# A change to a kernel

A Trainium2 kernel in raw Bass. Each change is traced through the code before it is run; then its result is given, and at the end why.

## The inputs

From the reference program:

~~~python
D_MODEL = 1024
BATCH = 1
SEQ = 256
DEPTH = 2
DEC_BATCH = 1
DEC_SEQ = 64
PAST_LEN = 512
CHUNK = 64
POOL_WINDOWS = (2, 4, 8, 16)
N_POOL_GROUPS = len(POOL_WINDOWS)
POOL_GW = D_MODEL // N_POOL_GROUPS
POOL_BUF = max(POOL_WINDOWS) - 1
WINDOW = 128
N_BACK = WINDOW // CHUNK
HEAD_DIM = 64
N_HEADS = D_MODEL // HEAD_DIM
N_KV_HEADS = 4
GROUP = N_HEADS // N_KV_HEADS
D_FF = 7 * D_MODEL // 2
N_EXPERTS = 8
TOP_K = 2
PLE_DIM = 256
EPS = 1e-6
N_A = DEPTH // 2
N_B = DEPTH - N_A
N_DENSE = (DEPTH + 1) // 2
N_MOE = DEPTH // 2
NEG = -1e30
kernel_name = 'yoco_pool_swa_sink_stream_step'
_drawn_inputs = setup_inputs
def setup_inputs(seed: int = 0) -> dict:
    key = jax.random.key(seed)
    ks = iter(jax.random.split(key, 40))
    f32 = jnp.float32
    def nrm(shape, scale=1.0):
        return jax.random.normal(next(ks), shape, f32) * scale
    kv_buf = _kv_buf_len()
    kvw = N_KV_HEADS * HEAD_DIM
    qw = N_HEADS * HEAD_DIM
    return {
        'x_prompt': nrm((BATCH, SEQ, D_MODEL)),
        'x_sample': nrm((DEC_BATCH, DEC_SEQ, D_MODEL)),
        'state_pool': nrm((N_A, DEC_BATCH, POOL_BUF, D_MODEL)),
        'cache_k': nrm((DEC_BATCH, kv_buf, N_KV_HEADS, HEAD_DIM)),
        'cache_v': nrm((DEC_BATCH, kv_buf, N_KV_HEADS, HEAD_DIM)),
        'p_prompt': nrm((DEPTH, BATCH, SEQ, PLE_DIM)),
        'p_sample': nrm((DEPTH, DEC_BATCH, DEC_SEQ, PLE_DIM)),
        'g_mix': 1.0 + nrm((DEPTH, D_MODEL), 0.05),
        'g_ffn': 1.0 + nrm((DEPTH, D_MODEL), 0.05),
        'g_ple': 1.0 + nrm((DEPTH, D_MODEL), 0.05),
        'g_kv': 1.0 + nrm((D_MODEL,), 0.05),
        'g_final': 1.0 + nrm((D_MODEL,), 0.05),
        'w_pool': nrm((N_A, N_POOL_GROUPS, POOL_GW, POOL_GW), POOL_GW ** -0.5),
        'pool_scale': 1.0 + nrm((N_A, D_MODEL), 0.1),
        'w_q': nrm((N_B, D_MODEL, qw), D_MODEL ** -0.5),
        'b_q': nrm((N_B, qw), 0.02),
        'w_k': nrm((D_MODEL, kvw), D_MODEL ** -0.5),
        'b_k': nrm((kvw,), 0.02),
        'w_v': nrm((D_MODEL, kvw), D_MODEL ** -0.5),
        'b_v': nrm((kvw,), 0.02),
        'w_o': nrm((N_B, qw, D_MODEL), qw ** -0.5),
        'sinks': nrm((N_B, N_HEADS), 0.5),
        'w1_dense': nrm((N_DENSE, D_MODEL, D_FF), D_MODEL ** -0.5),
        'w3_dense': nrm((N_DENSE, D_MODEL, D_FF), D_MODEL ** -0.5),
        'w2_dense': nrm((N_DENSE, D_FF, D_MODEL), D_FF ** -0.5),
        'w_router': nrm((N_MOE, D_MODEL, N_EXPERTS), D_MODEL ** -0.5),
        'b_router': nrm((N_MOE, N_EXPERTS), 0.01),
        'w1_moe': nrm((N_MOE, N_EXPERTS, D_MODEL, D_FF), D_MODEL ** -0.5),
        'w3_moe': nrm((N_MOE, N_EXPERTS, D_MODEL, D_FF), D_MODEL ** -0.5),
        'w2_moe': nrm((N_MOE, N_EXPERTS, D_FF, D_MODEL), D_FF ** -0.5),
        'w_ple_proj': nrm((DEPTH, PLE_DIM, D_MODEL), PLE_DIM ** -0.5),
        'w_ple_gate': nrm((DEPTH, D_MODEL, D_MODEL), D_MODEL ** -0.5),
    }
def setup_inputs(seed=0):
    import zlib
    import numpy as np
    out = dict(_drawn_inputs(seed))
    spreads = {}
    factors = {'g_ple': 2.957, 'b_q': 8.0, 'b_k': 3.053, 'sinks': 34.518, 'b_router': 4.858, 'b_v': 2.674}
    for name, (base, spread) in spreads.items():
        noise = np.random.default_rng([zlib.crc32(name.encode()), seed]).standard_normal(out[name].shape)
        drawn = base * np.exp(spread * noise) if base else spread * noise
        out[name] = __import__('jax').numpy.asarray(drawn.astype(out[name].dtype))
    for name, factor in factors.items():
        out[name] = (out[name] * factor).astype(out[name].dtype)
    return out
~~~

## The kernel

This version passes the check below. Parts that the changes do not touch are left out, as marked.

~~~python
import concourse.bass as bass
from concourse import mybir
from contextlib import ExitStack
F32 = mybir.dt.float32
F32R = mybir.dt.float32r
BF16 = mybir.dt.bfloat16
I32 = mybir.dt.int32
U32 = mybir.dt.uint32
ALU = mybir.AluOpType
ACT = mybir.ActivationFunctionType
AX = mybir.AxisListType
P = 128
D, TP, TS = 1024, 256, 64
T = TP + TS
KC = D // P
FF = 3584
FC = FF // P
NE = 8
# ... lines 19 to 24 left out
G_MIX0, G_FFN0, G_PLE0, G_KV, G_MIX1, G_FFN1, G_PLE1, G_FIN, POOL_SC, B_Q, B_K, B_V = range(12)
# ... lines 26 to 28 left out
Q_UP = 1
# ... lines 30 to 35 left out
Q_O = Q_Q + 4
Q_EMB = Q_O + 4
# ... lines 38 to 56 left out
def build(nc, A):
    ctx = ExitStack()
    with ctx:
        def sb(name, shape, dt=F32):
            return ctx.enter_context(nc.sbuf_tensor("s_" + name, shape, dt))
        def sem(name):
            return ctx.enter_context(nc.semaphore(name))
        PS = ctx.enter_context(nc.psum_tensor("PS", [P, 8, 512], F32))
# ... lines 65 to 69 left out
        xT = sb("xT", [P, KC, T])
# ... lines 71 to 83 left out
        iota = sb("iota", [P, T])
# ... lines 85 to 95 left out
        rt = sb("rt", [P, 3, 4])
        oh = sb("oh", [P, 3, NE])
        gate = sb("gate", [P, 3, NE])
        eq = sb("eq", [P, 3, NE])
        sel = sb("sel", [P, 3, NE], BF16)
        posm = sb("posm", [P, 3, NE])
        tg = sb("tg", [P, 3, 5], BF16)
        gpart = sb("gpart", [P, 3, NE, 3], BF16)
        grest = sb("grest", [P, 3, NE])
        Pm = sb("Pm", [P, 3, P], BF16)
        PT = sb("PT", [P, T], F32R)
        sn, gs = sb("sn", [P, 2]), sb("gs", [P, 1])
        ix, ixn, ixs = sb("ix", [P, 1], U32), sb("ixn", [P, 1], U32), sb("ixs", [P, 1], U32)
# ... lines 109 to 111 left out
        cnt = sb("cnt", [1, 4])
# ... lines 113 to 117 left out
        Ah3, Al3 = view(Ah, 0, KC * T, KC), view(Al, 0, KC * T, KC)
# ... lines 119 to 151 left out
        x_loaded = [sem("x_loaded0"), sem("x_loaded1")]
        rows_loaded = [sem(f"rows_loaded{t}") for t in range(3)]
        g_loaded, ssq_ready, std3_ready, hrows_ready = sem("g_loaded"), sem("ssq_ready"), sem("std3_ready"), sem("hrows_ready")
        built, inv_ready, head_ready, bands, band_done = sem("built"), sem("inv_ready"), sem("head_ready"), sem("bands"), sem("band_done")
        vec_loaded, small_loaded, hist_loaded, p_loaded, cache_loaded = (sem(n) for n in (
            "vec_loaded", "small_loaded", "hist_loaded", "p_loaded", "cache_loaded"))
        raw_loaded = [sem(f"raw_loaded{s}") for s in range(NRAW)]
        pool_stored, kv_stored, y_stored = sem("pool_stored"), sem("kv_stored"), sem("y_stored")
        hi_ready, lo_ready, unit_done = sem("hi_ready"), sem("lo_ready"), sem("unit_done")
        slots_freed = sem("slots_freed")
        half_done, part_done, kv_left = sem("half_done"), sem("part_done"), sem("kv_left")
        consts, chain = sem("consts"), sem("chain")
        sq_ready, stat_done, std_ready, x_ready = sem("sq_ready"), sem("stat_done"), sem("std_ready"), sem("x_ready")
        sum_ready, sgr_ready, gm_ready, gsc_ready, kvs_ready, qs_ready = (sem(n) for n in ("sum_ready", "sgr_ready", "gm_ready", "gsc_ready", "kvs_ready", "qs_ready"))
        h_ready, hh_ready, hl_ready = sem("h_ready"), sem("hh_ready"), sem("hl_ready")
        ph_ready, pl_ready = sem("ph_ready"), sem("pl_ready")
        silu_done, gu_ready, gh_ready, gl_ready = sem("silu_done"), sem("gu_ready"), sem("gh_ready"), sem("gl_ready")
        eple_ready, sig_ready = sem("eple_ready"), sem("sig_ready")
        k_ready, vT_ready, vt_done, v_ready, q_ready = (sem(n) for n in ("k_ready", "vT_ready", "vt_done", "v_ready", "q_ready"))
        masked, crossed = sem("masked"), sem("crossed")
        score_done, max_ready, exp_done, p_ready = sem("score_done"), sem("max_ready"), sem("exp_done"), sem("p_ready")
        pT_done, pT_ready, pv_done, oh_ready, ol_ready = sem("pT_done"), sem("pT_ready"), sem("pv_done"), sem("oh_ready"), sem("ol_ready")
        lg_done, top_ready, gexp_ready, sel_ready, pos_done, routed = (sem(n) for n in (
            "lg_done", "top_ready", "gexp_ready", "sel_ready", "pos_done", "routed"))
        hrow_done, hrow_ready = sem("hrow_done"), sem("hrow_ready")
        ixs_ready, ixn_ready, empty_ready = sem("ixs_ready"), sem("ixn_ready"), sem("empty_ready")
        rows_stored, xrow_loaded, ix_ready, sn_ready, fetch_begun = sem("rows_stored"), sem("xrow_loaded"), sem("ix_ready"), sem("sn_ready"), sem("fetch_begun")
        msilu_done, gum_ready, t_done, th_ready, tl_ready = (sem(n) for n in ("msilu_done", "gum_ready", "t_done", "th_ready", "tl_ready"))
        P_ready, gath_done, xh_ready, xl_ready, slots_done, gs_ready = (sem(n) for n in (
# ... lines 181 to 186 stand in the diff
        block = ctx.enter_context(nc.Block())
        @block.sync
        def _(sp):
            def load(q, src, r=0):
                if q >= NRAW:
                    sp.wait_ge(lo_ready, r * NRAW + (q - NRAW + 1))
                if not isinstance(r, int):
                    sp.sem_inc(slots_freed, 1)
                sp.dma_start(raw[:, q % NRAW, :], src).then_inc(raw_loaded[q % NRAW], 16)
            def trunk(q):
                load(q, A["w_trunk"][q])
            def trunk_at(q, r):
                load(q, A["w_trunk"][bass.ds(r * NRAW + q, 1)].rearrange("a p n -> p (a n)"), r)
            def expert(e, n, r=0):
                load(Q_MOE + n, A["w_moe"][bass.ds(e * NU + n, 1)].rearrange("a p n -> p (a n)"), r)
            for t in range(3):
                r = TS if t == 2 else P
                sp.dma_start(xrows[0:r, t, :], A["x_rows"][P * t:P * t + r, :]).then_inc(rows_loaded[t], 16)
# ... lines 205 to 215 stand in the diff
            sp.dma_start(wr[:, :, :], A["w_router"].rearrange("(k p) n -> p k n", p=P)).then_inc(small_loaded, 16)
            sp.dma_start(pT[:, :].rearrange("p (k t) -> p k t", k=2), A["pT"][0].rearrange("(k p) t -> p k t", p=P)).then_inc(p_loaded, 16)
            with sp.Fori(0, 3) as i:
                for n in range(5, 11):
                    trunk_at(Q_UP + n, i)
            for q in range(Q_UP + 23, Q_DOWN + 2):
                trunk(q)
            with sp.Fori(0, 2) as i:
                for d in range(2, 8):
                    trunk_at(Q_DOWN + d, i)
            for q in range(Q_PROJ, Q_Q):
                trunk(q)
            sp.wait_ge(pl_ready, 1)
            sp.dma_start(pT[:, :].rearrange("p (k t) -> p k t", k=2), A["pT"][1].rearrange("(k p) t -> p k t", p=P)).then_inc(p_loaded, 16)
            for q in range(Q_Q, Q_MOE):
                trunk(q)
            sp.wait_ge(k_ready, 2)
            sp.wait_ge(v_ready, 2)
            sp.wait_ge(cache_loaded, 32)
            sp.dma_start(A["kT_prompt"].rearrange("(a p) t -> p a t", p=P), kTt[:, :, TP - 128:TP]).then_inc(kv_stored, 16)
            sp.dma_start(A["kT_sample"].rearrange("(a p) t -> p a t", p=P), kTt[:, :, TP + 64:TP + 192]).then_inc(kv_stored, 16)
            sp.dma_start(A["v_prompt"], vv[:, 1, :]).then_inc(kv_stored, 16)
            sp.dma_start(A["v_sample"][0:64], vv[64:128, 3, :]).then_inc(kv_stored, 16)
            sp.dma_start(A["v_sample"][64:128], vv[0:64, 2, :]).then_inc(kv_stored, 16)
            for n in range(NRAW):
                expert(0, n)
            for t in range(3):
                r = TS if t == 2 else P
                sp.wait_ge(hrow_ready, 2 * t + 2)
                sp.dma_start(rows_dram[P * t:P * t + r, :], hrow[0:r, t, :]).then_inc(rows_stored, 16)
            sp.wait_ge(xrow_loaded, 16)
            sp.wait_ge(routed, 1)
# ... lines 248 to 254 left out
            for n in range(NRAW, NU):
                expert(NE - 1, n, last)
                if n == NBACK - 4:
                    sp.wait_ge(y_summed, m * (16 * NE) + (64 + 16 * (NE - 1)))
                    for t in range(3):
                        r = TS if t == 2 else P
                        sp.dma_start(yback[0:r, t, :], y_dram[P * t:P * t + r, :]).then_inc(y_back, 16)
            for n in range(4):
                load(Q_MOE + NU + n, A["w_trunk"][Q_MOE + n], last)
            for t in range(3):
                r = TS if t == 2 else P
                sp.wait_ge(yfirst_ready, t + 1)
                sp.wait_ge(ysecond_ready, t + 1)
                sp.dma_start(A["y"][P * t:P * t + r, :], yrows[0:r, t, :]).then_inc(y_stored, 16)
            sp.wait_ge(pool_stored, 32)
            sp.wait_ge(kv_stored, 80)
            sp.wait_ge(y_stored, 48)
        NCONST = 13
        @block.gpsimd
        def _(pool):
            pool.memset(ones[:, :], 1.0).then_inc(consts, 1)
            pool.memset(eps[:, :], EPS).then_inc(consts, 1)
            pool.iota(iota_i[:, :], pattern=[[1, 16]], base=1, channel_multiplier=0).then_inc(consts, 1)
            pool.dma_start(hrows[TS:TS + HIST, 2, :], A["hist"]).then_inc(hist_loaded, 16)
# ... lines 279 to 318 left out
            pool.dma_start(A["pool_prompt"], hrows[P - HIST:P, 1, :]).then_inc(pool_stored, 16)
            pool.dma_start(A["pool_sample"], hrows[TS - HIST:TS, 2, :]).then_inc(pool_stored, 16)
            pool.wait_ge(unit_done, Q_PROJ + 1)
# ... lines 322 to 327 left out
            def gather_rows(count):
                pool.wait_ge(ix_ready, count)
                pool.sem_inc(fetch_begun, 1)
                pool.indirect_dma_start(xrow, None, rows_dram, bass.IndirectOffsetOnAxis(ix[:, 0:1], 0)).then_inc(xrow_loaded, 16)
            pool.wait_ge(gate_ready, 1)
            pool.tensor_copy(gpart[:, :, :, 0], gate[:, :, :]).then_inc(gpart_ready, 1)
            pool.wait_ge(gpart_ready, 1)
            pool.tensor_tensor(grest[:, :, :], gate[:, :, :], gpart[:, :, :, 0], ALU.subtract).then_inc(gpart_ready, 1)
            pool.wait_ge(gpart_ready, 2)
            pool.tensor_copy(gpart[:, :, :, 1], grest[:, :, :]).then_inc(gpart_ready, 1)
            pool.wait_ge(gpart_ready, 3)
            pool.tensor_tensor(gpart[:, :, :, 2], grest[:, :, :], gpart[:, :, :, 1], ALU.subtract).then_inc(gpart_ready, 1)
# ... lines 340 to 344 left out
            with pool.Fori(0, m * NE + (NE - 1)) as i:
# ... lines 346 to 350 left out
                pool.indirect_dma_start(y_dram, bass.IndirectOffsetOnAxis(ixs[:, 0:1], 0), yrow, None,
                                        compute_op=ALU.add).then_inc(y_summed, 16)
        @block.scalar
        def _(act):
# ... lines 355 to 358 left out
            def hi(q, r=0):
                act.wait_ge(raw_loaded[q % NRAW], r * 16 + 16 * (q // NRAW + 1))
                if q >= NSPL:
                    act.wait_ge(unit_done, r * NRAW + (q - NSPL + 1))
# ... lines 363 to 368 left out
            def squares(k, c0, c1):
                for c in range(c0, c1):
                    act.wait_ge(x_ready, KC * (k - 1) + c + 1)
                    nc.scalar.activation(squared(k)[:, c, :], xT[:, c, :], ACT.Square).then_inc(sq_ready, 1)
# ... lines 373 to 379 left out
            def weighted(g, k, c0, c1):
                out = hT if k == 4 else xw
                for c in range(c0, c1):
                    act.wait_ge(x_ready, KC * (k - 1) + c + 1)
                    nc.scalar.activation(out[:, c, :], xT[:, c, :], ACT.Copy, scale=vec[:, g, c:c + 1]).then_inc(h_ready, 1)
            def high_g(s, g, k, c0=0, c1=KC):
                for c in range(c0, c1):
                    act.wait_ge(x_ready, KC * (k - 1) + (c | (k == 1)) + 1)
                    nc.scalar.activation(operand(Ah, s, c), xT[:, c, :], ACT.Copy, scale=vec[:, g, c:c + 1]).then_inc(hh_ready, 1)
# ... lines 389 to 397 left out
            for c in range(KC):
                act.wait_ge(band_done, c + 1)
                nc.scalar.activation(Ah3[:, c, :], PS[:, c, 0:T], ACT.Copy).then_inc(hh_ready, 1)
# ... lines 401 to 497 left out
            act.dma_start(vv[:, 3, :], A["cache_v"]).then_inc(cache_loaded, 16)
# ... lines 499 to 531 left out
            def high_o(j):
                act.wait_ge(pv_done, j + 1)
                nc.scalar.activation(Ah3[:, j, :], PS[:, PVBANK[j % 2], 0:T], ACT.Copy).then_inc(oh_ready, 1)
# ... lines 535 to 562 left out
            for n in range(6):
# ... lines 564 to 568 left out
                if n == 3:
                    act.wait_ge(top_ready, 1)
                    nc.scalar.activation(rt[:, :, 1], rt[:, :, 0], ACT.Exp).then_inc(gexp_ready, 1)
# ... lines 572 to 583 left out
            def turn(at, last):
# ... lines 585 to 587 left out
                for n in range(NU):
                    kind, b = SEQ[n // 2]
                    if n % 2 and kind == "g":
                        act.wait_ge(unit_done, at(NU) + (Q_MOE + n + 1))
# ... lines 592 to 599 left out
                    if n == NU - 1:
                        act.wait_ge(unit_done, at(NU) + (Q_MOE + NU))
# ... lines 602 to 617 left out
        def _(pe):
            def mm(out, w, m, start, stop, **kw):
                return nc.tensor.matmul(out, w, m, start=start, stop=stop, **kw)
            def mm3(out, wh, wl, xh, xl, start, stop, **kw):
                mm(out, wh, xh, start, False, **kw)
                mm(out, wh, xl, False, False, **kw)
                return mm(out, wl, xh, False, stop, **kw)
            def unit(q, k, r=0):
                pe.wait_ge(lo_ready, r * NRAW + (q + 1))
                return (s[:, q % NSPL, :].rearrange("p (k n) -> p k n", k=k) for s in (Sh, Sl))
# ... lines 628 to 633 left out
            def norm(k):
                pe.wait_ge(sum_ready, k)
                mm(PS[:, STATB[k], 0:T], ones[:, :], squared(k)[:, 0, :], True, True).then_inc(stat_done, 1)
# ... lines 637 to 657 left out
            def pooled(g):
                wh, wl = unit(Q_POOL, KC)
                pe.wait_ge(hl_ready, 2 * g + 2)
                for c in (2 * g, 2 * g + 1):
                    o = P * (c % 2)
                    for i in (2 * g, 2 * g + 1):
                        last = mm3(PS[:, c, 0:T], wh[:, i, o:o + P], wl[:, i, o:o + P], Ah3[:, i, :], Al3[:, i, :], i == 2 * g, i == 2 * g + 1)
                    last.then_inc(unit_done if c == KC - 1 else part_done, 1)
# ... lines 666 to 672 left out
            def up_unit(j, r=0):
                wh, wl = unit(Q_UP + j, KC, r)
# ... lines 675 to 678 left out
                        pe.wait_ge(std_ready, 2)
                elif j % 2 == 0:
                    pe.wait_ge(gm_ready, r * 3 + b)
                else:
                    pe.wait_ge(gu_ready, r * 6 + (2 * b + 2))
                for f in range(2):
                    last = dense(PS[:, 4 * own + 2 * (j % 2) + f, 0:T], wh, wl, f, Ah3, Al3)
                last.then_inc(unit_done, 1)
# ... lines 687 to 694 stand in the diff
                            last = mm3(PS[:, bank + f, 0:T], wh[:, k, P * f:P * f + P], wl[:, k, P * f:P * f + P], operand(Ah, s, k), operand(Al, s, k),
                                       k == 0, k == KC - 1, skip_group_check=True)
# ... lines 697 to 704 stand in the diff
                for j in range(6):
                    up_unit(j, i)
            for j in range(24, 2 * NUP):
                up_unit(j)
            def down_unit(d, r=0):
                wh, wl = unit(Q_DOWN + d, 2, r)
                pe.wait_ge(gl_ready, r * 6 + (d + 1))
                o = GUOFF[d]
                gh, gl = view(Ah, o, 2 * T, 2), view(Al, o, 2 * T, 2)
                for c in range(KC):
                    if d == 0 and c == 4:
                        pe.wait_ge(gu_ready, 2 * NUP + 2)
                    for f in range(2):
                        last = mm3(PS[:, (c + 4) % 8, 0:T], wh[:, f, P * c:P * c + P], wl[:, f, P * c:P * c + P], gh[:, f, :], gl[:, f, :],
                                   d == 0 and f == 0, True, skip_group_check=True)
                    last.then_inc(unit_done if c == KC - 1 else part_done, 1)
# ... lines 721 to 725 left out
            def embed(layer, q, ns):
                wh, wl = unit(q, 2)
                pe.wait_ge(pl_ready, layer + 1)
                pAh, pAl = (view(x, PA[layer], 2 * T, 2) for x in (Ah, Al))
                for n in ns:
                    c = ORDS[layer][n]
                    bank = EBANK[n] if layer else c
                    if not layer:
                        pe.wait_ge(x_ready, KC + n + 1)
                    elif n < 6:
                        pe.wait_ge(hrow_ready, n + 1)
                    else:
                        pe.wait_ge(eple_ready, KC + n - 5)
                    for i in range(2):
                        last = mm3(PS[:, bank, 0:T], wh[:, i, P * c:P * c + P], wl[:, i, P * c:P * c + P], pAh[:, i, :], pAl[:, i, :], i == 0, i == 1)
                    last.then_inc(unit_done if n == KC - 1 else part_done, 1)
            def gate_phase(layer, k, s, q, r):
# ... lines 743 to 745 left out
                for u in range(4):
                    wh, wl = unit(q + 1 + u, KC, r)
                    for f in range(2):
# ... lines 749 to 755 left out
                        dense(PS[:, c, 0:T], wh, wl, f, Ah3, Al3, (hl_ready, KC * s)).then_inc(unit_done if f else half_done, 1)
# ... lines 757 to 779 left out
            def scores(j):
                a, b0 = j // 4, 2 * (j % 2)
                def part(b, half, c0, cols, q0, keys):
                    o = 64 * b
                    return mm(PS[64 * half:64 * half + 64, b0 + b, c0:c0 + cols], qT[o:o + 64, j, q0:q0 + 64],
                              kTt[o:o + 64, a, keys:keys + cols], True, True, skip_group_check=True)
# ... lines 786 to 803 left out
            for u in range(4):
# ... lines 805 to 816 left out
                for f in range(2):
                    dense(PS[:, QBANK[u] + f, 0:T], wh, wl, f, Ah3, Al3, (hl_ready, 4 * KC)).then_inc(unit_done if f else half_done, 1)
# ... lines 819 to 870 left out
            def logits(k0, k1, blocks):
                for k in range(k0, k1):
                    for t in blocks:
                        r = TS if t == 2 else P
                        last = mm(PS[0:r, LBANK[t], 8 + NE * t:8 + NE * t + NE], hT[:, k, P * t:P * t + r], wr[:, k, :], k == 0, k == KC - 1,
                                  skip_group_check=True)
                return last
            for u in range(4):
                wh, wl = unit(Q_O + u, KC)
                if u >= 2:
                    pe.wait_ge(x_ready, 3 * KC + 2 * u - 2)
                for f in range(2):
                    dense(PS[:, 2 * (u % 2) + f, 0:T], wh, wl, f, Ah3, Al3, (ol_ready, 0)).then_inc(unit_done if f else half_done, 1)
            pe.wait_ge(h_ready, 4)
            rows(0)
            pe.wait_ge(small_loaded, 48)
            pe.wait_ge(h_ready, 6)
            logits(0, 6, (0, 1))
            pe.wait_ge(h_ready, KC)
            logits(6, KC, (0, 1))
# ... lines 891 to 897 stand in the diff
                    w = trib if i == t else onesb
                    last = mm(PS[:, 1, 8 * t:8 * t + 8], w[:, :], sel[:, i, :], i == 0, i == min(t, 2))
            last.then_inc(pos_done, 1)
            def gather(count):
                pe.wait_ge(xrow_loaded, count * 16)
                for hf in range(2):
                    for c in range(4):
                        last = nc.tensor.transpose(PS[:, 1 + 3 * hf, P * c:P * c + P], xrow[:, 512 * hf + P * c:512 * hf + P * c + P], ident[:, :])
                    last.then_inc(gath_done, 1)
            def slot_info():
# ... lines 908 to 914 stand in the diff
            pe.wait_ge(eple_ready, KC + 8)
            gather(1)
            pe.wait_ge(routed, 1)
            m = pe.value_load(extra[0:1, 0:1], min_val=0, max_val=2)
            def turn(at, last):
                def up(kind, b, h):
                    n = POS[kind, b] + h
                    bank = 2 + 2 * (b % 2) + (kind == "u")
                    if kind == "g" and b == 0:
                        pe.wait_ge(xl_ready, at(2) + (h + 1))
                    if kind == "g" and b != 1 and h == 0:
                        pe.wait_ge(gum_ready, at(NBK) + (b + 1 if b == 0 else b))
                    wh, wl = unit(Q_MOE + n, 4, at(RND))
                    for k in range(4):
                        done = mm3(PS[:, bank, :], xgh[:, 4 * h + k, :], xgl[:, 4 * h + k, :], wh[:, k, :], wl[:, k, :],
                                   h == 0 and k == 0, h == 1 and k == 3)
                    done.then_inc(unit_done, 1)
# ... lines 932 to 937 left out
                def down(b, h):
# ... lines 939 to 942 left out
                    wh, wl = unit(Q_MOE + POS["d", b] + h, 2, at(RND))
# ... lines 944 to 950 left out
                    done.then_inc(unit_done, 1)
# ... lines 952 to 960 left out
                for kind, b in SEQ:
# ... lines 962 to 965 left out
                    for h in range(2):
                        n = POS[kind, b] + h
                        if n == NSLOT and not last:
                            pe.wait_ge(P_ready, at(1) + 2)
# ... lines 970 to 983 left out
            for c in range(KC):
# ... lines 985 to 988 left out
                mm(PS[:, c, 0:T], ysl[:, o], PT[:, :], False, True).then_inc(scat_done, 1)
            gate_phase(1, 5, 5, Q_MOE + NU - 1, end)
        @block.vector
        def _(v):
            links = [0]
            def link(ins):
                links[0] += 1
                ins.then_inc(chain, 1)
                v.wait_ge(chain, links[0])
            def lo(q, r=0):
                for half in range(2):
                    v.wait_ge(hi_ready, r * (2 * NRAW) + (2 * q + half + 1))
                    o = half * (UNIT // 2)
                    last = nc.vector.tensor_tensor(Sl[:, q % NSPL, o:o + UNIT // 2], raw[:, q % NRAW, o:o + UNIT // 2],
                                                   Sh[:, q % NSPL, o:o + UNIT // 2].bitcast(F32), ALU.subtract)
                last.then_inc(lo_ready, 1)
            def low(out, x, high, done):
                return nc.vector.tensor_tensor(out, x, high.bitcast(F32), ALU.subtract).then_inc(done, 1)
            def norm(k):
                v.wait_ge(std_ready, k + 1)
                link(nc.vector.reciprocal(rstd[:, :], std[:, :]))
            def low_g(s, g, c):
                v.wait_ge(hh_ready, KC * s + c + 1)
                nc.vector.scalar_tensor_tensor(out=operand(Al, s, c), in0=xT[:, c, :], scalar=vec[:, g, c:c + 1], in1=operand(Ah, s, c).bitcast(F32),
                                               op0=ALU.mult, op1=ALU.subtract).then_inc(hl_ready, 1)
            def tree(k):
# ... lines 1015 to 1018 left out
                nc.vector.tensor_tensor(q3[:, 0, :], q3[:, 0, :], q3[:, 1, :], ALU.add).then_inc(sum_ready, 1)
            def added(k, c):
                v.wait_ge(sq_ready, KC * k + c + 1)
                ins = nc.vector.tensor_tensor(squared(k)[:, 0, :], squared(k)[:, 0, :], squared(k)[:, c, :], ALU.add)
# ... lines 1023 to 1030 left out
            link(nc.vector.tensor_copy(st[:, 0:16], iota_i[:, :]))
            nc.vector.reciprocal(inv[:, :], st[:, 0:16]).then_inc(inv_ready, 1)
            v.wait_ge(head_ready, 1)
            link(nc.vector.tensor_tensor(head, head, ident[:, 0:16], ALU.subtract))
# ... lines 1035 to 1040 left out
            def normed(t):
                r = TS if t == 2 else P
                v.wait_ge(std3_ready, t + 1)
                link(nc.vector.reciprocal(rs[0:r, t:t + 1], std3[0:r, t:t + 1]))
                v.wait_ge(g_loaded, 16)
                nc.vector.scalar_tensor_tensor(out=hrows[0:r, t, :], in0=xrows[0:r, t, :], scalar=rs[0:r, t:t + 1], in1=gB[0:r, :],
                                               op0=ALU.mult, op1=ALU.mult).then_inc(hrows_ready, 1)
            band(0, WINDOWS[0])
            band(1, WINDOWS[1])
            normed(0)
            band(2, WINDOWS[2])
            band(3, WINDOWS[3])
            normed(1)
            normed(2)
            lo(0)
            for c in range(KC):
# ... lines 1057 to 1065 stand in the diff
                    v.wait_ge(part_done, c + 1)
                else:
# ... lines 1068 to 1074 stand in the diff
            lo(3)
            norm(1)
            v.wait_ge(pool_stored, 32)
            def glu_dense(r, b, out):
                bank = 6 if isinstance(r, int) and r == 0 and b == 1 else 2
                v.wait_ge(silu_done, r * 6 + (2 * b + 4))
                nc.vector.tensor_tensor(sg, sg, rstd2, ALU.mult).then_inc(sgr_ready, 1)
                v.wait_ge(sgr_ready, r * 3 + (b + 1))
                v.wait_ge(unit_done, r * 6 + (Q_UP + 2 * b + 2))
                nc.vector.tensor_tensor(out, sg, PS[:, bank:bank + 2, 0:T], ALU.mult).then_inc(gu_ready, 2)
            def gate_scaled(r, b):
                bank = 4 if isinstance(r, int) and r == 0 and b == 1 else 0
                v.wait_ge(silu_done, r * 6 + (2 * b + 2))
                v.wait_ge(unit_done, r * 6 + (Q_UP + 2 * b + 1))
                nc.vector.tensor_tensor(gmt, PS[:, bank:bank + 2, 0:T], rstd2, ALU.mult).then_inc(gm_ready, 1)
            def six_units(i, at, j0=0):
                for j in range(j0, 6):
# ... lines 1092 to 1095 left out
                    lo(Q_UP + j + NSPL, i)
            lo(Q_UP + NSPL)
# ... lines 1098 to 1123 left out
            for c in range(KC):
                if c < KC - 1:
                    v.wait_ge(part_done, 7 * NUP + c + 1)
                else:
                    v.wait_ge(unit_done, Q_PROJ)
                nc.vector.tensor_tensor(xT[:, c, :], xT[:, c, :], PS[:, (c + 4) % 8, 0:T], ALU.add).then_inc(x_ready, 1)
# ... lines 1130 to 1132 left out
            def gate_phase(layer, k, s, g, q, r, ahead):
# ... lines 1134 to 1139 left out
                for c in range(KC + 1):
                    if c < KC:
                        if c % 2:
                            v.wait_ge(unit_done, r * NRAW + (q + 2 + c // 2))
                        else:
                            v.wait_ge(half_done, 12 * layer + c // 2 + 1)
                        nc.vector.tensor_tensor(sig[:, c % 2, :], PS[:, c, 0:T], rstd[:, :], ALU.mult).then_inc(gsc_ready, 1)
                    if c:
# ... lines 1148 to 1151 left out
                        nc.vector.tensor_tensor(xT[:, d, :], xT[:, d, :], gtm[:, d % 2, :], ALU.add).then_inc(x_ready, 1)
# ... lines 1153 to 1168 left out
            for a in range(2):
                nc.vector.tensor_tensor(hT[:, 2 * a:2 * a + 2, :], PS[:, 2 * a:2 * a + 2, 0:T], rstd2, ALU.mult).then_inc(kvs_ready, 1)
# ... lines 1171 to 1174 left out
            def query_scaled(u):
                if u >= 2:
                    v.wait_ge(q_ready, 2 * u - 2)
                v.wait_ge(unit_done, Q_Q + u + 1)
                nc.vector.tensor_tensor(hT[:, 4 + 2 * (u % 2):6 + 2 * (u % 2), :], PS[:, QBANK[u]:QBANK[u] + 2, 0:T], rstd2,
                                        ALU.mult).then_inc(qs_ready, 1)
# ... lines 1181 to 1209 left out
            def probabilities(j):
# ... lines 1211 to 1216 left out
                for h in range(2):
                    nc.vector.tensor_scalar(pp[:, b0 + h, 0:256], pp[:, b0 + h, 0:256], acc[:, h:h + 1], None, ALU.mult)
                    nc.vector.tensor_scalar(pp[:, b0 + h, 256:384], pp[:, b0 + h, 256:384], acc[:, 2 + h:3 + h], None, ALU.mult).then_inc(p_ready, 1)
# ... lines 1220 to 1235 left out
            for u in range(4):
                for c in (2 * u, 2 * u + 1):
                    if c % 2:
                        v.wait_ge(unit_done, Q_O + u + 1)
                    else:
                        v.wait_ge(half_done, 9 + u)
                    nc.vector.tensor_tensor(xT[:, c, :], xT[:, c, :], PS[:, c % 4, 0:T], ALU.add).then_inc(x_ready, 1)
                    if c >= 2:
                        added(4, c - 1)
                if u < 2:
                    lo(Q_O + u + 4)
            added(4, KC - 1)
            v.wait_ge(std_ready, 5)
            nc.vector.reciprocal(rsc[:, 0:2], stdc[:, 0:2])
            link(nc.vector.reciprocal(rsc[0:TS, 2:3], stdc[0:TS, 2:3]))
# ... lines 1251 to 1253 left out
            for t in range(3):
                r = TS if t == 2 else P
                last = nc.vector.scalar_tensor_tensor(out=lg[0:r, t, :], in0=PS[0:r, LBANK[t], 8 + NE * t:8 + NE * t + NE], scalar=rsc[0:r, t:t + 1],
                                                      in1=br[0:r, :], op0=ALU.mult, op1=ALU.add)
            link(last)
            for t in range(3):
                last = nc.vector.max(top[:, t, :], lg[:, t, :])
            link(last)
            for t in range(3):
                last = nc.vector.max_index(topi[:, t, :], top[:, t, :], lg[:, t, :])
            link(last)
            nc.vector.tensor_tensor(rt[:, :, 0], top[:, :, 1], top[:, :, 0], ALU.subtract).then_inc(top_ready, 1)
            link(nc.vector.tensor_copy(rt[:, :, 2:4], topi[:, :, 0:2]))
            numbers = iota[:, None, 0:NE].broadcast_to([P, 3, NE])
            def column(c):
                return rt[:, :, c:c + 1].broadcast_to([P, 3, NE])
            nc.vector.tensor_tensor(gate[:, :, :], numbers, column(2), ALU.is_equal)
# ... lines 1271 to 1291 stand in the diff
                v.wait_ge(P_ready, steps)
                nc.vector.tensor_scalar(posm[:, :, bass.ds(e, 1)], posm[:, :, bass.ds(e, 1)], float(-P), None, ALU.add).then_inc(stepped, 1)
            def low_x(hf, count):
                v.wait_ge(xh_ready, count)
                low(view(Al, 512 * hf, 512), PS[:, 1 + 3 * hf, :], view(Ah, 512 * hf, 512), xl_ready)
            def take_slots(count):
                v.wait_ge(slots_done, count)
                nc.vector.reduce_sum(sn[:, 0:1], PS[:, 1, 0:2], AX.X)
                nc.vector.reduce_sum(sn[:, 1:2], PS[:, 1, 2:5], AX.X).then_inc(sn_ready, 1)
                v.wait_ge(sn_ready, count)
                nc.vector.tensor_scalar(ix[:, :], sn[:, 0:1], float(T), float(T - 1), ALU.add, ALU.min).then_inc(ix_ready, 1)
            def place_slots(count):
                nc.vector.scalar_tensor_tensor(out=empty[:, :], in0=sn[:, 0:1], scalar=0.0, in1=slot[:, :],
                                               op0=ALU.is_ge, op1=ALU.mult).then_inc(empty_ready, 1)
                v.wait_ge(empty_ready, count)
                nc.vector.scalar_tensor_tensor(out=ixn[:, :], in0=sn[:, 0:1], scalar=float(T), in1=empty[:, :],
# ... lines 1308 to 1320 stand in the diff
            low_x(0, 1)
            low_x(1, 2)
            lo(Q_O + 7)
            v.wait_ge(routed, 1)
            m = v.value_load(extra[0:1, 0:1], min_val=0, max_val=2)
            def turn(at, last, following=None):
                def low_t(b):
                    v.wait_ge(th_ready, at(NBK) + (b + 1))
                    o = 1024 + 512 * (b % 2)
                    low(view(Al, o, 512), PS[:, 0, :], view(Ah, o, 512), tl_ready)
                for n in range(NU):
                    kind, b = SEQ[n // 2]
                    if n % 2 and kind == "u":
                        v.wait_ge(msilu_done, at(NBK) + (b + 1))
                        v.wait_ge(unit_done, at(NU) + (Q_MOE + n + 1))
                        nc.vector.tensor_tensor(gum[:, b % 2, :], sgm[:, b % 2, :], PS[:, 3 + 2 * (b % 2), :], ALU.mult).then_inc(gum_ready, 1)
                    if n % 2 == 0 and kind == "u" and b:
                        low_t(b - 1)
                    if last:
                        if n == 0:
                            nc.vector.tensor_scalar(PT[:, :], iota[:, :], -float(T), sn[:, 0:1], ALU.add, ALU.is_equal).then_inc(PT_ready, 1)
                        if n % 2 == 0 and 0 <= n - NBACK < 2 * KC:
                            c = (n - NBACK) // 2
                            v.wait_ge(yT_done, c + 1)
                            nc.vector.tensor_tensor(xT[:, c, :], xT[:, c, :], PS[:, 1, 0:T], ALU.add).then_inc(y_added, 1)
# ... lines 1346 to 1361 left out
                    if n == NU - 1:
                        if last:
                            for hf in range(2):
                                v.wait_ge(yh_ready, hf + 1)
                                nc.vector.scalar_tensor_tensor(out=view(ysl, 512 * hf, 512), in0=PS[:, 6 + hf, :], scalar=gs[:, 0:1],
                                                               in1=view(ysh, 512 * hf, 512).bitcast(F32),
                                                               op0=ALU.mult, op1=ALU.subtract).then_inc(yl_ready, 1)
# ... lines 1369 to 1376 left out
            for c in range(KC):
                v.wait_ge(scat_done, c + 1)
                nc.vector.tensor_tensor(xT[:, c, :], xT[:, c, :], PS[:, c, 0:T], ALU.add).then_inc(x_ready, 1)
# ... lines 1380 to 1390 left out
            for t in range(3):
                r = TS if t == 2 else P
                v.wait_ge(hrow_done, 10 + t)
                nc.vector.tensor_scalar(yrows[0:r, t, 512:D], PS[0:r, 3 + t, :], rsc[0:r, t:t + 1], None, ALU.mult).then_inc(ysecond_ready, 1)
def kernel(**inputs):
# ... lines 1396 to 1406 left out
    bv[:, 0:2] = a["b_v"].reshape(2, P).T
# ... lines 1408 to 1410 left out
    sink = np.zeros((P, 40), sk.dtype)
# ... lines 1412 to 1415 left out
    def rows(w, n):
        return w.reshape(n, -1, P, w.shape[1]).transpose(0, 2, 1, 3).reshape(n, P, UNIT)
    def columns(w, u):
        return rows(w[:, 256 * u:256 * u + 256], 1)
    wq = a["w_q"][0].reshape(D, 16, 64)[:, heads].reshape(D, D)
    wo = a["w_o"][0].reshape(16, 64, D)[heads].reshape(D, D)
    moe = np.empty((NE, NU, P, UNIT), a["w1_moe"].dtype)
    for n in range(NU):
        kind, b = SEQ[n // 2]
        h = n % 2
        if kind == "d":
            o = 512 * b + 256 * h
            moe[:, n] = rows(a["w2_moe"][0][:, o:o + 256].reshape(NE * 256, D), NE)
        else:
            w = a["w1_moe" if kind == "g" else "w3_moe"][0][:, 512 * h:512 * h + 512, 512 * b:512 * b + 512]
            moe[:, n] = rows(w.reshape(NE * 512, 512), NE)
# ... lines 1432 to 1438 stand in the diff
        "br": np.broadcast_to(a["b_router"][0], (P, NE)),
        "sinks": sink,
        "cache_kT": a["cache_k"][0].transpose(1, 2, 0).reshape(256, 128),
        "cache_v": a["cache_v"][0].reshape(128, 256),
        "w_trunk": np.concatenate(
            [rows(a["w_pool"][0].reshape(D, 256), 1)]
            + [columns(a[w][0], u) for u in range(NUP) for w in ("w1_dense", "w3_dense")]
            + [rows(a["w2_dense"][0], NUP), rows(a["w_ple_proj"][0], 1)] + [columns(a["w_ple_gate"][0], u) for u in range(4)]
            + [rows(a["w_k"], 1), rows(a["w_v"], 1)] + [columns(wq, u) for u in range(4)] + [columns(wo, u) for u in range(4)]
            + [rows(a["w_ple_proj"][1], 1)] + [columns(a["w_ple_gate"][1], u) for u in range(4)], 0),
        "w_moe": moe.reshape(NE * NU, P, UNIT), "w_router": a["w_router"][0],
# ... lines 1450 to 1453 left out
    A, arrays = {}, {}
    for name, x in ins.items():
        arrays["in_" + name] = np.ascontiguousarray(x)
        A[name] = nc.dram_tensor("in_" + name, x.shape, mybir.dt.from_np(x.dtype), kind="ExternalInput").ap()
    for name, shape in outs.items():
        A[name] = nc.dram_tensor("out_" + name, shape, F32, kind="ExternalOutput").ap()
    build(nc, A)
    r = run(nc, [arrays], core_ids=[0]).results[0]
    o = {name: np.asarray(r["out_" + name]) for name in outs}
# ... lines 1463 to 1468 left out
~~~

## The check

Each version is built for the chip and then run in the instruction-level simulator with its race detector on. The run must end, and the outputs must be finite and agree with the reference within bounds. A version can fail by a data race, a semaphore race, a deadlock, NaN or inf, wrong values, a read of memory that it has not written, or a refusal by the build. The simulator fills memory that was never written with NaN and refuses most reads of bytes that still belong to an earlier tile.

## Change 1, to the kernel above

~~~diff
--- before.py
+++ after.py
@@ -181,6 +181,7 @@
             "P_ready", "gath_done", "xh_ready", "xl_ready", "slots_done", "gs_ready"))
         y_ready, y_summed, y_back, yT_done, y_added, stepped = (sem(n) for n in (
             "y_ready", "y_summed", "y_back", "yT_done", "y_added", "stepped"))
+        number_ready, number_done, number_taken = sem("number_ready"), sem("number_done"), sem("number_taken")
         rs_ready, yfirst_ready, ysecond_ready = sem("rs_ready"), sem("yfirst_ready"), sem("ysecond_ready")
         PT_ready, yh_ready, yl_ready, scat_done, gate_ready, gpart_ready = (sem(n) for n in (
             "PT_ready", "yh_ready", "yl_ready", "scat_done", "gate_ready", "gpart_ready"))
@@ -205,11 +206,12 @@
                 if t == 0:
                     sp.dma_start(gB, A["g_rows"]).then_inc(g_loaded, 16)
             trunk(Q_POOL)
+            trunk(Q_UP)
             sp.dma_start(vec[:, :, :], A["vec"]).then_inc(vec_loaded, 16)
-            xin = A["xT"].rearrange("(k p) t -> p k t", p=P)
+            trunk(Q_UP + 1)
             for c in (0, 4):
-                sp.dma_start(xT[:, c:c + 4, :], xin[:, c:c + 4, :]).then_inc(x_loaded[c // 4], 16)
-            for q in range(Q_UP, Q_UP + 5):
+                sp.dma_start(xT[:, c:c + 4, :], A["xT"][:, c * T:c * T + 4 * T].rearrange("p (k t) -> p k t", k=4)).then_inc(x_loaded[c // 4], 16)
+            for q in range(Q_UP + 2, Q_UP + 5):
                 trunk(q)
             sp.dma_start(br[:, :], A["br"]).then_inc(small_loaded, 16)
             sp.dma_start(sinks[:, :], A["sinks"]).then_inc(small_loaded, 16)
@@ -687,8 +689,6 @@
             def chunk_by_chunk(q, banks, s, left=None):
                 w = [tuple(unit(q + n, KC)) for n in range(len(banks))]
                 for k in range(KC):
-                    if s == 1 and k == KC - 1:
-                        norm(1)
                     pe.wait_ge(hl_ready, KC * s + k + 1)
                     for (wh, wl), bank in zip(w, banks):
                         for f in range(2):
@@ -697,8 +697,28 @@
                     if left is not None and k < KC - 1:
                         last.then_inc(left, 1)
                 last.then_inc(unit_done, len(banks))
-            pe.wait_ge(x_ready, 4)
-            chunk_by_chunk(Q_UP, (0, 2), 1)
+            def first_units():
+                w = [tuple(unit(Q_UP, KC))]
+                def part(n, k):
+                    for f in range(2):
+                        last = mm3(PS[:, 2 * n + f, 0:T], w[n][0][:, k, P * f:P * f + P], w[n][1][:, k, P * f:P * f + P], Ah3[:, k, :], Al3[:, k, :],
+                                   k == 0, k == KC - 1, skip_group_check=True)
+                    return last
+                pe.wait_ge(x_ready, 2)
+                for k in range(4):
+                    pe.wait_ge(hl_ready, KC + k + 1)
+                    part(0, k)
+                w.append(tuple(unit(Q_UP + 1, KC)))
+                pe.wait_ge(x_ready, 4)
+                for k in range(4):
+                    part(1, k)
+                for k in range(4, KC):
+                    pe.wait_ge(hl_ready, KC + k + 1)
+                    part(0, k)
+                    last = part(1, k)
+                last.then_inc(unit_done, 2)
+            first_units()
+            norm(1)
             for j in range(2, 6):
                 up_unit(j)
             with pe.Fori(1, 4) as i:
@@ -891,7 +911,6 @@
             norm_columns(4)
             logits(0, KC, (2,)).then_inc(lg_done, 1)
             rows(1)
-            embed(1, Q_EMB, range(2))
             pe.wait_ge(sel_ready, 1)
             for t in range(4):
                 for i in range(min(t, 2) + 1):
@@ -908,7 +927,12 @@
                 for t in range(3):
                     last = mm(PS[:, 1, 0:5], Pm[:, t, :], tg[:, t, :], t == 0, t == 2)
                 last.then_inc(slots_done, 1)
-            embed(1, Q_EMB, range(2, 4))
+            embed(1, Q_EMB, range(1))
+            pe.wait_ge(number_ready, 1)
+            for t in range(3):
+                last = mm(PS[:, 1, 0:2], Pm[:, t, :], tg[:, t, 0:2], t == 0, t == 2)
+            last.then_inc(number_done, 1)
+            embed(1, Q_EMB, range(1, 4))
             pe.wait_ge(P_ready, 1)
             slot_info()
             embed(1, Q_EMB, range(4, KC))
@@ -1057,9 +1081,12 @@
                 v.wait_ge(hh_ready, c + 1)
                 low(Al3[:, c, :], PS[:, c, 0:T], Ah3[:, c, :], hl_ready)
             lo(1)
-            lo(2)
             v.wait_ge(vec_loaded, 16)
             for c in range(KC):
+                if c == 4:
+                    for d in range(4):
+                        low_g(1, G_FFN0, d)
+                    lo(2)
                 if c % 4 == 0:
                     v.wait_ge(x_loaded[c // 4], 16)
                 if c < KC - 1:
@@ -1068,7 +1095,7 @@
                     v.wait_ge(unit_done, Q_POOL + 1)
                 nc.vector.scalar_tensor_tensor(out=xT[:, c, :], in0=PS[:, c, 0:T], scalar=vec[:, POOL_SC, c:c + 1],
                                                in1=xT[:, c, :], op0=ALU.mult, op1=ALU.add).then_inc(x_ready, 1)
-                if c:
+                if c > 4:
                     low_g(1, G_FFN0, c - 1)
             low_g(1, G_FFN0, KC - 1)
             tree(1)
@@ -1271,21 +1298,13 @@
             link(nc.vector.tensor_tensor(oh[:, :, :], numbers, column(3), ALU.is_equal))
             link(nc.vector.tensor_tensor(eq[:, :, :], gate[:, :, :], oh[:, :, :], ALU.add))
             nc.vector.tensor_tensor(sel[:, :, :], eq[:, :, :], valid[:, :, :], ALU.mult).then_inc(sel_ready, 1)
-            v.wait_ge(gexp_ready, 1)
-            link(nc.vector.tensor_scalar(rt[:, :, 0], rt[:, :, 1], 1.0, None, ALU.add))
-            link(nc.vector.reciprocal(rt[:, :, 0], rt[:, :, 0]))
-            link(nc.vector.tensor_tensor(rt[:, :, 1], rt[:, :, 1], rt[:, :, 0], ALU.mult))
-            nc.vector.tensor_tensor(gate[:, :, :], gate[:, :, :], column(0), ALU.mult)
-            link(nc.vector.tensor_tensor(oh[:, :, :], oh[:, :, :], column(1), ALU.mult))
-            nc.vector.tensor_tensor(gate[:, :, :], gate[:, :, :], oh[:, :, :], ALU.add).then_inc(gate_ready, 1)
             v.wait_ge(pos_done, 1)
             link(nc.vector.scalar_tensor_tensor(out=posm[:, :, :], in0=PS[:, 1, 0:24].rearrange("p (t e) -> p t e", t=3), scalar=1.0,
                                                 in1=sel[:, :, :], op0=ALU.add, op1=ALU.mult))
             nc.vector.tensor_scalar(posm[:, :, :], posm[:, :, :], -1.0, None, ALU.add).then_inc(stepped, 1)
-            most = nc.vector.reduce_max(cnt[0:1, 0:1], PS[0:1, 1, 24:32], AX.X)
+            link(nc.vector.reduce_max(cnt[0:1, 0:1], PS[0:1, 1, 24:32], AX.X))
             def one_hots(e, steps):
                 v.wait_ge(stepped, steps)
-                v.wait_ge(gpart_ready, 4)
                 for t in range(3):
                     nc.vector.tensor_scalar(Pm[:, t, :], iota[:, 0:P], posm[:, t, bass.ds(e, 1)], None, ALU.is_equal)
                 nc.vector.tensor_copy(tg[:, :, 2:5], gpart[:, :, bass.ds(e, 1), :]).then_inc(P_ready, 1)
@@ -1308,13 +1327,32 @@
                                                op0=ALU.add, op1=ALU.add).then_inc(ixn_ready, 1)
             def use_gates(count):
                 nc.vector.tensor_copy(gs[:, :], sn[:, 1:2]).then_inc(gs_ready, 1)
-            one_hots(0, 1)
-            link(most)
+            v.wait_ge(stepped, 1)
+            for t in range(3):
+                last = nc.vector.tensor_scalar(Pm[:, t, :], iota[:, 0:P], posm[:, t, 0:1], None, ALU.is_equal)
+            last.then_inc(number_ready, 1)
+            v.wait_ge(gexp_ready, 1)
+            link(nc.vector.tensor_scalar(rt[:, :, 0], rt[:, :, 1], 1.0, None, ALU.add))
+            link(nc.vector.reciprocal(rt[:, :, 0], rt[:, :, 0]))
+            link(nc.vector.tensor_tensor(rt[:, :, 1], rt[:, :, 1], rt[:, :, 0], ALU.mult))
+            nc.vector.tensor_tensor(gate[:, :, :], gate[:, :, :], column(0), ALU.mult)
+            link(nc.vector.tensor_tensor(oh[:, :, :], oh[:, :, :], column(1), ALU.mult))
+            nc.vector.tensor_tensor(gate[:, :, :], gate[:, :, :], oh[:, :, :], ALU.add).then_inc(gate_ready, 1)
+            v.wait_ge(number_done, 1)
+            nc.vector.reduce_sum(sn[:, 0:1], PS[:, 1, 0:2], AX.X).then_inc(number_taken, 1)
+            v.wait_ge(number_taken, 1)
+            nc.vector.tensor_scalar(ix[:, :], sn[:, 0:1], float(T), float(T - 1), ALU.add, ALU.min).then_inc(ix_ready, 1)
             nc.vector.tensor_scalar(cnt[0:1, 1:2], cnt[0:1, 0:1], float(P), None, ALU.is_gt)
             link(nc.vector.tensor_scalar(cnt[0:1, 2:3], cnt[0:1, 0:1], float(2 * P), None, ALU.is_gt))
             link(nc.vector.tensor_tensor(cnt[0:1, 3:4], cnt[0:1, 1:2], cnt[0:1, 2:3], ALU.add))
             nc.vector.tensor_copy(extra[0:1, 0:1], cnt[0:1, 3:4]).then_inc(routed, 1)
-            take_slots(1)
+            v.wait_ge(gpart_ready, 4)
+            nc.vector.tensor_copy(tg[:, :, 2:5], gpart[:, :, 0:1, :]).then_inc(P_ready, 1)
+            v.wait_ge(P_ready, 1)
+            nc.vector.tensor_scalar(posm[:, :, 0:1], posm[:, :, 0:1], float(-P), None, ALU.add).then_inc(stepped, 1)
+            v.wait_ge(slots_done, 1)
+            nc.vector.reduce_sum(sn[:, 1:2], PS[:, 1, 2:5], AX.X).then_inc(sn_ready, 1)
+            v.wait_ge(sn_ready, 1)
             lo(Q_O + 6)
             place_slots(1)
             use_gates(1)
@@ -1432,7 +1470,7 @@
     ins = {
         "x_rows": np.concatenate([a["x_prompt"][0], a["x_sample"][0]], 0),
         "g_rows": np.broadcast_to(a["g_mix"][0], (P, D)),
-        "xT": np.concatenate([a["x_prompt"][0], a["x_sample"][0]], 0).T,
+        "xT": np.concatenate([a["x_prompt"][0], a["x_sample"][0]], 0).T.reshape(KC, P, T).transpose(1, 0, 2).reshape(P, KC * T),
         "pT": np.concatenate([a["p_prompt"][:, 0], a["p_sample"][:, 0]], 1).transpose(0, 2, 1),
         "hist": a["state_pool"][0, 0],
         "vec": np.stack(vecs, 1),
~~~

### Trace

1. The hunks in order.
- Three semaphores appear: `number_ready`, `number_done`, `number_taken`.
- Sync loads `trunk(Q_UP)` and `trunk(Q_UP + 1)` earlier, and `xT` comes from a repacked DRAM array.
- `chunk_by_chunk` loses `norm(1)`. `first_units` replaces its call on banks 0 to 3, and `norm(1)` follows.
- `embed(1, Q_EMB, range(2))` before the position matmuls goes away.
- PE gains a number matmul into `PS[:, 1, 0:2]`, between embed 0 and embeds 1 to 3.
- Vector moves `lo(2)` and `low_g` 0..3 to c == 4.
- Vector moves the gate arithmetic after `Pm`. `reduce_max` is linked, and `one_hots` loses its `gpart_ready` wait.
- Vector opens out the first `one_hots` and `take_slots`, with `ix` made before `slots_done`.
- The host packs `xT`.

2. Packing. `.T` gives [1024, 320]. Reshape (8,128,320), transpose and reshape put x[k*128+p, t] at row p, column k*320+t. The DMA for c=0 reads columns 0..1279 and for c=4 reads 1280..2559, each viewed as k=4. Each feeds its own `x_loaded` with 16. The data is the same as before.

3. Load order. The Fori over `trunk_at` advances six units per `r * NRAW`, so NRAW is 6. Units 0 to 5 use raw slots 0 to 5 with no wait, so their order is free. Each slot has its own semaphore.

4. Could Vector hang at c == 4? It has issued xT adds 0..3, so `x_ready` reaches 4. `high_g` for c=0..3 waits for (c|1)+1, which is 2, 2, 4, 4. `low_g` d then waits for `hh_ready` 9..12. Vector formerly ran `lo(2)` before any `x_ready`, so hi(2) on ScalarE cannot stand behind an x wait. ScalarE's exact order here is left out. For c=5,6,7 `low_g` takes 4,5,6, then 7: eight in all. `low_g(4)` comes after add 5, and its high part needs `x_ready` 6, which is then present. The add of `xT` chunk d is complete before `low_g` reads it, through `hh_ready`.

5. Are `Ah3`/`Al3` overwritten while `pooled` reads them? Chunk pair g is read by group g. Add 2g+1 waits `part_done` (or `unit_done` for chunk 7) of that group, and `high_g` waits for that add. Al chunk d follows `hh_ready`. The reads are ordered.

6. `first_units`. Unit 1 waits `lo_ready` 2, `x_ready` 2 frees banks 0 and 1, and `hl_ready` 9..12 admits chunks 0..3. Unit 2 waits `lo_ready` 3, produced by `lo(2)` after the four `low_g`; `x_ready` 4 frees banks 2 and 3. Each bank has one start at k=0 and adds up to k=7. The last matmul adds 2, so `unit_done` goes 1 to 3 after all reads of both weight slots. `hi(4)`, which reuses slot 1, needs 2 and gets it only then. `norm(1)` then waits `sum_ready` 1, which Vector reaches without PE beyond `pooled`. Vector's `norm(1)` waits for a std that this produces. There is no cycle.

7. Position matmuls and first number. `sel_ready` admits the matmuls into bank 1, columns 0..31. Vector reads them into `posm` (linked) and into `cnt` by `reduce_max`, now linked. Only then come the three `Pm` writes and `number_ready`. Hence PE's number matmul cannot hit either read. `tg[:, t, 0:2]` is written in left-out code; the printed lines do not show its writer.

8. Does the move of the gate arithmetic hang? `number_ready` needs only `pos_done` and `stepped` 1. After it PE can run the number matmul and embeds 1..3 without the gates. `gexp_ready` comes from ScalarE after `top_ready`. Pool then turns `gate_ready` into `gpart_ready` 4, Vector copies `tg[:, :, 2:5]`, and `P_ready` 1 admits `slot_info`. No cycle shows. `gate` and `oh` are still linked where they were.

9. `posm` and `stepped`. The `-P` step follows `number_done`, which PE gave after `number_ready`, so the `Pm` operations had read `posm`. `P_ready` and `stepped` end at 1 and 2 as before. `cnt` is linked before its comparisons. The later `one_hots` calls need no fresh `gpart` wait, since Vector already waited for 4.

10. Number read against `slot_info`. Vector reads `PS[:, 1, 0:2]`, waits `number_taken` 1, and only later signals `P_ready`. `slot_info` waits for that, so its rewrite of bank 1 is ordered after the read.

11. What used to protect bank 1 from `gather(1)`? `take_slots` ran both `reduce_sum` reads, waited `sn_ready`, and then wrote `ix` with `ix_ready`. Pool's gather waits `ix_ready`, and PE's `gather` waits `xrow_loaded` 16 before it transposes into `PS[:, 1 + 3 * hf, ...]`. So the row fetch proved that Vector had finished with bank 1.

12. Now `ix_ready` 1 is signalled after `number_taken`, ahead of `routed`, `P_ready` and `slots_done`. The read `nc.vector.reduce_sum(sn[:, 1:2], PS[:, 1, 2:5], AX.X)` comes afterwards, behind `v.wait_ge(slots_done, 1)`. PE runs `slot_info()`, embeds 4..7, `pe.wait_ge(eple_ready, KC + 8)`, then `gather(1)`. The first transpose (hf=0, c=0) writes bank 1 columns 0..127, the same bytes as 2:5.

13. Does another wait close this? `sn_ready` is waited on by Vector alone in the printed lines. `routed` is signalled before the read, and PE waits for it only after `gather(1)`. `gpart_ready` and `gate_ready` also precede the read. `eple_ready` comes from the embed evacuations, which are not on Vector in the fully printed stretch. They follow PE's `part_done`/`unit_done`; their code is left out, as are Pool's lines just before its loop. A weight load that would tie ScalarE to `lo(Q_O + 6)`, the next Vector step after the read, would be unit Q_O+12, far later. No printed edge runs from the `sn[:, 1:2]` read to the transpose.

14. In time, the read should usually win, since embeds 4..7 stand between. That is not an ordering. The PSUM page of the Trainium skill says accesses by two engines to one bank and quadrant must be kept apart by a semaphore, and that the chip does not arbitrate them. A detector based on ordering would report a Vector read against a PE write in bank 1.

15. Weighing. The early part and the arithmetic hold. The fault is the early `ix_ready`: it removes the only visible proof that the gate columns of bank 1 were read before `gather(1)` overwrites them. Values would probably stay right, so a race report is the expected first failure. What remains uncertain is a left-out wait on ScalarE or Pool that might supply the edge.

Verdict before the run: it fails with a data race (chance of passing: 25 in 100).

### Result

The version failed with a data race.

~~~text
PsumBankConflict: PSUM bank conflict (core 0): PE WRITE(PS) and the earlier DVE READ(PS) both use PSUM bank 1, partitions 0-31, and nothing orders them: the earlier instruction is DVE instruction #475 and engine PE is only synchronized with DVE instructions through #473.
Prior Instruction I-8255 : DVE TensorReduce wait:S[slots_done]>=1 out=[dt.float32@s_sn_set+1:[[2, 128], [1, 1]]] in=[dt.float32@PS_set+514:[[4096, 128], [1, 3]]] op=AluOpType.add axis=AxisListType.X  update:S[sn_ready]++1
Current Instruction I-5464 :  PE Matmult wait:S[xrow_loaded]>=16 out=[dt.float32@PS_set+512:[[4096, 128], [1, 128]]] in=[dt.float32@s_ident_set:[[128, 128], [1, 128]], dt.float32@s_G_set+7936:[[8960, 128], [1, 128]]] start_tensor_calc=True stop_tensor_calc=True is_transpose=True tile_size=(128, 128) tile_position=(0, 0) 
~~~

## Trying a fix

Steps 11 to 13 found this fault. The DVE read at `PS_set+514`, three wide, is `sn[:, 1:2]` taking bank 1 columns 2 to 4; the PE write at `PS_set+512`, 128 wide, is the first transpose of `gather(1)`, released by `xrow_loaded`. PE needs proof of that read through `sn_ready`.

~~~diff
--- before.py
+++ after.py
@@ -938,4 +938,5 @@
             embed(1, Q_EMB, range(4, KC))
             pe.wait_ge(eple_ready, KC + 8)
+            pe.wait_ge(sn_ready, 1)
             gather(1)
             pe.wait_ge(routed, 1)
~~~

The read of columns 2 to 4 itself raises `sn_ready`, so the wait orders it before both transposes, while `ix_ready` stays early. PE has already signalled `slots_done`, so no cycle appears. A second increment of `sn_ready` needs `slots_done` 2, which PE gives only after this wait, so the count is safe. What remains is a fault behind the first one, likely in left-out Pool or ScalarE lines that relied on the old order. Chance of passing: 86 in 100.

The patched version passed the check.

The pass confirms that the wait on `sn_ready` cures the fault, though the patched version was not run on a chip. It keeps the early `ix_ready` and the row fetch; PE gives up only the freedom to start the transposes before the gate columns are read. "Both transposes" miscounts: `gather(1)` makes eight, in two halves, and four of them write bank 1.

## Why change 1 failed

The deciding rule is on the Trainium skill's PSUM page: accesses by two engines to one bank and quadrant need a semaphore, and the chip does not arbitrate. Before the change, `take_slots(1)` made both reductions before it wrote `ix`, so the row fetch itself proved that bank 1 had been read. A chip has the same missing order: a late read would take transposed data as gates or collide; how often is not run.

The trace in hindsight. The verdict before the run was right, and steps 11 to 13 decided it. Step 4 rested partly on the left-out ScalarE order, step 7 left the writer of `tg[:, t, 0:2]` open, and step 13 rested on left-out ScalarE and Pool lines. The message settles step 13: no hidden wait orders the pair. The patched version, which adds only the PE wait, passed the check and so settles the doubts of steps 4 and 7 as far as the simulator goes. No second fault showed.

To carry over. When a change signals an index or fetch earlier than the last read of a PSUM bank, check whether that signal's chain was what kept the bank's next writer behind the read, and find another semaphore that does so.
